# A change to a kernel

A Trainium2 kernel in raw Bass. Each change is traced through the code before it is run; then its result is given, and at the end why.

## The inputs

From the reference program:

~~~python
D_MODEL = 1024
BATCH = 1
SEQ = 1024
DEPTH = 1
DEC_BATCH = 8
DEC_SEQ = 1
PAST_LEN = 8192
PAGE_SIZE = 128
D_MIX = D_MODEL
C_A = D_MIX // 2
C_B = D_MIX - C_A
HEAD_A = 64
H_A = C_A // HEAD_A
LORA_DECAY = 32
LORA_AAA = 32
LORA_GATE = 96
N_SHIFT = 3 * C_A + LORA_DECAY + LORA_AAA + LORA_GATE
N_IN = N_SHIFT + 2 * C_B
SPLIT_A = (C_A, 2 * C_A, 3 * C_A, 3 * C_A + LORA_DECAY, 3 * C_A + LORA_DECAY + LORA_AAA)
CONV_W = 4
LRU_BLOCKS = 8
LRU_BW = C_B // LRU_BLOCKS
LRU_C = 8.0
N_GROUPS = 4
EXP_PER_GROUP = 4
N_EXPERTS = N_GROUPS * EXP_PER_GROUP
TOP_K = 2
D_EXPERT = 256
ALPHA = (2 * DEPTH) ** 0.25
BETA = (8 * DEPTH) ** -0.25
LN_EPS = 1e-5
GN_EPS = 64e-5
kernel_name = "hymba_rwkv7_rglru_hmoe_deepnorm_step"
~~~

The reference program's inputs, by name, type and shape:

~~~text
x_prompt: float32 [1, 1024, 1024]
x_sample: float32 [8, 1, 1024]
c_prompt: float32 [1, 1024]
c_sample: float32 [8, 1024]
state_wkv: float32 [1, 8, 8, 64, 64]
state_shift: float32 [1, 8, 1024]
state_conv: float32 [1, 8, 3, 512]
state_lru: float32 [1, 8, 512]
w_ada: float32 [1, 1024, 6144]
b_ada: float32 [1, 6144]
w_in: float32 [1, 1024, 2720]
mu_shift: float32 [1, 1696]
w0: float32 [1, 512]
w_decay_up: float32 [1, 32, 512]
a0: float32 [1, 512]
w_a_up: float32 [1, 32, 512]
w_g_up: float32 [1, 96, 512]
k_k: float32 [1, 512]
k_a: float32 [1, 512]
r_k: float32 [1, 8, 64]
lnx_gain: float32 [1, 512]
lnx_bias: float32 [1, 512]
conv_w: float32 [1, 4, 512]
conv_b: float32 [1, 512]
w_rgate: float32 [1, 8, 64, 64]
b_rgate: float32 [1, 512]
w_igate: float32 [1, 8, 64, 64]
b_igate: float32 [1, 512]
lru_lambda: float32 [1, 512]
w_out: float32 [1, 1024, 1024]
ln1_gain: float32 [1, 1024]
ln1_bias: float32 [1, 1024]
w_router_group: float32 [1, 1024, 4]
b_router_group: float32 [1, 4]
w_router_expert: float32 [1, 1024, 16]
b_router_expert: float32 [1, 16]
w_exp_gate: float32 [1, 16, 1024, 256]
w_exp_up: float32 [1, 16, 1024, 256]
w_exp_down: float32 [1, 16, 256, 1024]
ln2_gain: float32 [1, 1024]
ln2_bias: float32 [1, 1024]
~~~

## The kernel

This version passes the check below. Parts that the changes do not touch are left out, as marked.

~~~python
from contextlib import ExitStack
import numpy as np
import concourse.bass as bass
from concourse import mybir
ALU = mybir.AluOpType
ACT = mybir.ActivationFunctionType
F32 = mybir.dt.float32
I32 = mybir.dt.int32
U32 = mybir.dt.uint32
AX_X = mybir.AxisListType.X
P = 128
D_MODEL = 1024
KC = D_MODEL // P
SEQ = 1024
DEC = 8
NTOK = SEQ + DEC
NCOL = NTOK + DEC
NJ = 4
HEAD = 64
CHUNK = 64
HALF = 512
GRP = 256
PAD = 3
# ... lines 24 to 37 left out
class Signal:
    def __init__(self, ctx, nc, name):
        self.sem = ctx.enter_context(nc.semaphore(name))
        self.n = 0
    def on(self, ins, k=1):
        ins.then_inc(self.sem, k)
        self.n += k
# ... lines 45 to 50 stand in the diff
    h2_scr = nc.dram_tensor("h2_scr", (NTOK, D_MODEL), F32, kind="Internal").ap()
    slot_scr = nc.dram_tensor("slot_scr", (STEPS * P, D_MODEL), F32, kind="Internal").ap()
    with ExitStack() as ctx:
        def sb(name, shape, stack=ctx):
            return stack.enter_context(nc.sbuf_tensor(name, shape, F32))
        def sem(name):
            return ctx.enter_context(nc.semaphore(name))
        ps = ctx.enter_context(nc.psum_tensor("ps", [P, 8, 512], F32))
        arena = ctx.enter_context(nc.sbuf_tensor("arena", [P, ARENA], F32))
        at = [0]
        def take(n):
            at[0] += n
            assert at[0] <= ARENA
            return arena[:, at[0] - n:at[0]]
# ... lines 65 to 70 left out
        ident = take(P)
        blk_ones = take(P)
        blk_mean = take(P)
# ... lines 74 to 81 stand in the diff
        iota_t = take(STEPS + 1)
        falling = take(4)
        diff_s = take(DEC)
        tok_id = take(9)
        valid = take(9)
# ... lines 87 to 97 left out
        rs = take(1)
# ... lines 99 to 133 left out
        def names(*ns):
            return {n: sem(n) for n in ns}
        h = names("up_mm", "gate_mm", "k_turns", "bonus_mm", "y_turns",
# ... lines 137 to 147 stand in the diff
        SAMP = {}
        for who, steps in (("pe", ("s_up", "s_norm", "s_gates", "s_bonmm", "s_turn", "s_yturn", "s_mean", "s_var")),
# ... lines 150 to 196 left out
        chain_v = Signal(ctx, nc, "chain_v")
        chain_a = Signal(ctx, nc, "chain_a")
        chain_p = Signal(ctx, nc, "chain_p")
        pk, pr, pv, prec = (take(PAD + NCOL) for _ in range(4))
        pwa = take(PAD + NCOL)[0:64]
        pgd = take(PAD + NCOL)[0:96]
        win = v3(take(3 * KC * P), 3)
# ... lines 204 to 210 left out
        kept, ARs = [], []
        for n in range(2):
            o = (2 + 8 * n) * HALF
            kept.append([work[:, o + i * HALF:o + (i + 1) * HALF] for i in range(8)])
            ARs.append(work[:, o:o + 2 * HALF].rearrange("p (w t) -> p w t", w=2))
        GB = 5888
# ... lines 217 to 227 stand in the diff
                    nonlocal o
                    o += n
# ... lines 230 to 244 stand in the diff
                self.vb = take(512)
                self.vtok = self.vb[:, 0:256].rearrange("p (a t) -> p a t", a=2)
# ... lines 247 to 256 stand in the diff
                [grpb[:, NMOD * i:NMOD * (i + 1)] for i in range(2)])
        brow0 = grpb[:, 9984:9984 + 512]
        mrow0 = grpb[:, 10496:10496 + 512]
# ... lines 260 to 266 left out
        at[0] = base
# ... lines 268 to 307 left out
        at[0] = late
# ... lines 309 to 315 left out
        at[0] = late
# ... lines 317 to 330 left out
        V, A, T, G = nc.vector, nc.scalar, nc.tensor, nc.gpsimd
        HV = {**h, **g_, **samp}
# ... lines 333 to 340 left out
        def _(sp):
# ... lines 342 to 348 left out
            for n in range(3):
                sp.dma_start(win[:, n % 3, :], w_in[n]).then_inc(ld_win[n % 3], 16)
            def load_win(n):
                sp.wait_ge(win_mm, 3 * (n - 3 + 2) + 3)
                sp.dma_start(win[:, n % 3, :], w_in[n]).then_inc(ld_win[n % 3], 16)
# ... lines 354 to 357 left out
            for u in range(2 * KC):
# ... lines 359 to 362 left out
                if u == 10:
# ... lines 364 to 371 stand in the diff
                sp.dma_start(wout[:, k, :], w_out[k]).then_inc(ld_wout, 16)
            sp.wait_ge(HV["half_done"], 2 * NJ)
            sp.wait_ge(HV["y_out"], 4 * NJ)
# ... lines 375 to 418 left out
        def _(pool):
            def link(ins):
                chain_p.on(ins)
                pool.wait_ge(chain_p.sem, chain_p.n)
            def select(t, pattern, op, base, cm):
                link(G.affine_select(out=t, in_=t, compare_op=op, fill=0.0, base=base, pattern=pattern,
                                     channel_multiplier=cm))
            def same_block(t, size):
# ... lines 427 to 435 stand in the diff
                for dst, src in ((rg, w_rg), (ig, w_ig)):
                    r0 = slice(64 * n, 64 * n + 64)
                    pool.dma_start(dst[r0, :, r0], src[:, r0, :].rearrange("j c d -> c j d")).then_inc(ld_samp, 16)
            link(G.memset(ones, 1.0))
            link(G.memset(eps[:, 1:2], GN_EPS))
            G.memset(eps[:, 0:1], LN_EPS).then_inc(consts_ready, 1)
# ... lines 442 to 465 stand in the diff
            link(G.iota(iota_t, [[P, STEPS + 1]], base=0, channel_multiplier=0, allow_small_or_imprecise_dtypes=True))
            link(G.iota(tok_id, [[P, 9]], base=0, channel_multiplier=1, allow_small_or_imprecise_dtypes=True))
            link(G.iota(falling, [[-1, 4]], base=4, channel_multiplier=0, allow_small_or_imprecise_dtypes=True))
            select(valid[:, 8:9], [[1, 1]], ALU.is_ge, DEC - 1, -1)
            select(tok_id[:, 8:9], [[1, 1]], ALU.is_ge, DEC - 1, -1)
            G.tensor_scalar(blk_mean, blk_ones, 1.0 / HEAD, None, ALU.mult).then_inc(consts_ready, 1)
# ... lines 472 to 478 left out
            def mod_rows(r):
                pool.wait_ge(mod_out, r + 1)
                link(G.tensor_tensor(mrow[:, r, :], mrow[:, r, :], brow[:, r, :], ALU.add))
                for c in range(4):
                    n = ((0, 0, 2, 2), (1, 1, 3, 3))[r][c]
                    pool.dma_start(mod_scr[n, :, 512 * (c % 2):512 * (c % 2) + 512],
# ... lines 485 to 492 stand in the diff
            pool.wait_ge(win_mm, 3 * (5 * NJ + 2))
# ... lines 494 to 496 left out
            pool.wait_ge(HV["y_out"], 16)
# ... lines 498 to 503 left out
            for n, q in enumerate((0, 1, 2, 4, 5)):
                src = flat[q].rearrange("(r k) -> r k", k=HEAD).unsqueeze(1).to_broadcast([64, 2, HEAD])
                pool.dma_start(s_row[:, n, :], src).then_inc(HV["s_rows"], 16)
            pool.dma_start(s_vr, flat[3].rearrange("(r k) -> r k", k=32)).then_inc(HV["s_rows"], 16)
            def modulate(i):
                rt = TILES[i][1]
                src = rowb if i < 8 else rows_s
# ... lines 511 to 516 left out
                G.tensor_tensor(n2[0:rt, i % 2, :], n2[0:rt, i % 2, :], src[0:rt, 2, :], ALU.add).then_inc(h2_ready, 1)
# ... lines 518 to 543 left out
            def finish(i):
                rt = TILES[i][1]
                pool.wait_ge(y_normed, i + 1)
                G.tensor_tensor(fz[i][0:rt], fz[i][0:rt], lnr[0:rt, 3, :], ALU.add).then_inc(y_ready, 1)
# ... lines 548 to 559 left out
        def _(pe):
# ... lines 561 to 581 left out
            for m in range(4):
                tr_ = T.transpose(bank[6][:, P * m:P * m + P], mrow0[:, P * m:P * m + P], ident)
            tr_.then_inc(xn_turned, 1)
            pe.wait_ge(consts_ready, 3)
# ... lines 586 to 602 stand in the diff
                            pe.wait_ge(mod_out, 1)
                        pe.wait_ge(ld_ada[u % 2], 16 * (u // 2 + 1))
                        mod_mms(u % KC, ada[u % 2])
                    if beside:
                        beside(c)
# ... lines 608 to 613 left out
            project(0, lambda k: wlo[:, k, 0:64], 64)
            project(1, lambda k: wlo[:, k, 64:160], 96)
            pe.wait_ge(ld_const, 16 * 9)
# ... lines 617 to 626 stand in the diff
                    if c == 0:
# ... lines 628 to 636 left out
                    if c == 1:
                        pe.wait_ge(HV["ta_ready"], 2 * j + 2)
                        pe.wait_ge(HV["sq_ready"], 2 * j + 2)
                        for n in range(8):
# ... lines 641 to 646 stand in the diff
                            for hh in range(2):
                                mm = T.matmul(bank[4 + 2 * (n // 4)][HEAD * hh:HEAD * hh + HEAD, P * (n % 4):P * (n % 4) + P],
# ... lines 649 to 654 stand in the diff
                            pe.wait_ge(HV["gates_tanh"], 2 * j + hf + 1)
                            pe.wait_ge(HV["rkp_ready"], 2 * j + hf + 1)
                            T.matmul(bank[3 + 2 * hf], blk_ones, kept[hf][7], start=True,
# ... lines 658 to 672 stand in the diff
                    it = 2 * j + hf
                    t0 = PAD + hf * HALF
                    AR0, AR1, bb, k2, Bh, Kh, eP, rkp = kept[hf]
                    AR = ARs[hf]
                    def heads():
                        for hh in range(2):
                            for a in range(2):
                                yield hh, a, slice(HEAD * hh, HEAD * hh + HEAD)
                    def stage(g, name, waits, products):
                        gi = 2 * it + g
                        for w in waits:
                            pe.wait_ge(HV[w], gi + 1)
# ... lines 685 to 692 stand in the diff
                        return slice(grp[g].c0 + P * a, grp[g].c0 + P * a + P)
                    def grams(m, n, g, src):
                        q = grp[g]
# ... lines 696 to 698 left out
                        mm.then_inc(HV[("gram_b", "gram_k")[n]], 1)
# ... lines 700 to 703 left out
                    else:
                        pe.wait_ge(HV["y_roots"], 2 * it)
# ... lines 706 to 718 stand in the diff
                        v0 = PAD + m * HALF + q.c0
                        pe.wait_ge(HV["ak_out"], 4 * j + 2 * m + g + 1)
                        for a in range(2):
                            for b_, o, src in ((2, 0, AR0_[:, toks(g, a)]), (2, 256, Kh_[:, toks(g, a)]),
                                               (3, 0, pv[:, v0 + P * a:v0 + P * a + P]),
# ... lines 724 to 778 stand in the diff
                                q.btok[HEAD * c:HEAD * c + HEAD, a, :]) for a in range(2) for c in range(2)])
                    def y_products(g):
                        q = grp[g]
# ... lines 782 to 786 left out
                    def state_step(g, n):
                        q = grp[g]
                        gi = 2 * it + g
                        if n == 0:
                            pe.wait_ge(HV["tt_out"], gi + 1)
                            pe.wait_ge(HV["rh_out"], gi + 1)
# ... lines 793 to 804 left out
                        t_ = slice(P * a + HEAD * c, P * a + HEAD * c + HEAD)
                        T.matmul(q.bank(1)[:, t_], S[:, n % 2, :], q.rh[:, t_], start=False,
                                 stop=(n == 3), skip_group_check=True)
                        T.matmul(out, q.tt[:, c, a, :], S[:, n % 2, :], start=False, stop=True).then_inc(state_mm, 1)
# ... lines 809 to 814 left out
                    pe.wait_ge(HV["y_out"], 2 * it + 1)
# ... lines 816 to 821 left out
                    if hf == 0:
                        grams(1, 1, 0, kept[1][3])
                    state_step(1, 3)
# ... lines 825 to 833 stand in the diff
                        mm = T.matmul(bank[5][:, 2 * n:2 * n + 2], tmp[:, P * n:P * n + P], one_head(blk_mean),
# ... lines 835 to 840 left out
                    pe.wait_ge(HV["y_sums"], 2 * it + 2)
# ... lines 842 to 899 left out
            for i in range(1, 9):
                if i == 4:
                    pe.wait_ge(HV["s_yrow"], 16)
                    T.transpose(bank[7][:, 0:SN], s_yrow, ident[0:SN, 0:SN]).then_inc(SAMP["s_yturn"][0], 1)
# ... lines 904 to 996 left out
        def _(act):
            def link(ins):
                chain_a.on(ins)
                act.wait_ge(chain_a.sem, chain_a.n)
# ... lines 1001 to 1013 left out
            def turned_out(i):
                r0, rt = TILES[i]
                act.wait_ge(xn_turned, i + 1)
                A.activation(hT[:, 4:8, r0:r0 + rt],
                             ps[:, 1 + 2 * (i % 3), :].rearrange("p (k t) -> p k t", k=4)[:, :, 0:rt],
                             ACT.Copy).then_inc(ht_act, 1)
# ... lines 1020 to 1030 left out
            for k in HT_ACT:
                last = A.activation(hT[:, k, 0:SEQ], hT[:, k, 0:SEQ], ACT.Identity, bias=modT[:, k, 0:1],
                                    scale=modT[:, 8 + k, 0:1])
            last.then_inc(ht_act, 1)
            def chunk_out(n, c, dst, gate=None):
                c0, w = COLS[c]
                act.wait_ge(win_mm, 3 * n + c + 1)
                if gate is None:
                    A.activation(dst[:, PAD + c0:PAD + c0 + w], ps[0:dst.shape[0], c, 0:w], ACT.Copy).then_inc(win_out, 1)
# ... lines 1040 to 1044 left out
            def project_out(n, dst, beside=None, gate=None):
                for c in range(3):
                    chunk_out(n, c, dst, gate)
                    u = 3 * n + c
                    if u in (KC - 1, 2 * KC - 1):
                        act.wait_ge(mod_mm, KC + u + 1)
                        A.activation(mrow[:, u // KC, :], ps[:, 7, :], ACT.Copy).then_inc(mod_out, 1)
                    if beside:
                        beside(c)
# ... lines 1054 to 1059 left out
            for j in range(NJ):
                def decays_norms(c):
                    if c == 0:
                        for hf in range(2):
                            sq, lam, cum, eN, aa, kk = prep_bufs[hf]
# ... lines 1065 to 1076 left out
                    if c == 2:
                        for hf in range(2):
                            sq, lam, cum, eN, aa, kk = prep_bufs[hf]
                            act.wait_ge(HV["cum_ready"], 2 * j + hf + 1)
                            A.activation(kept[hf][6], cum, ACT.Exp)
                            A.activation(lam, lam, ACT.Exp)
                            A.activation(eN, cum, ACT.Exp, scale=-1.0).then_inc(HV["exp_ready"], 1)
# ... lines 1084 to 1092 stand in the diff
                    act.wait_ge(HV["gate_mm"], 2 * j + hf + 1)
                    link(A.activation(tr, ps[:, 3 + 2 * hf, :], ACT.Tanh, scale=0.5, bias=dcol(D_RG, j)))
# ... lines 1095 to 1104 left out
                for hf in range(2):
                    it = 2 * j + hf
                    eP = kept[hf][6]
# ... lines 1108 to 1115 stand in the diff
                        A.activation(q.vb, q.bank(3), ACT.Copy)
# ... lines 1117 to 1134 stand in the diff
                        A.activation(Y[:, q.c0:q.c0 + GRP], q.bank(1)[:, 0:GRP], ACT.Copy).then_inc(HV["y_out"], 1)
                        if g == 0 and hf and j < NJ - 1:
                            chunk_out(7 + 5 * j, 0, pk)
                    act.wait_ge(HV["y_sums"], 2 * it + 1)
# ... lines 1139 to 1141 left out
                    act.wait_ge(HV["y_turns"], 3 * it + 2)
# ... lines 1143 to 1145 left out
            def tile_act(dst, src, f, scale, bias):
                for j in range(NJ):
                    s_ = dcol(scale, j) if isinstance(scale, int) else scale
                    last = A.activation(dst[:, j, :], src(j), f, scale=s_, bias=dcol(bias, j))
# ... lines 1150 to 1155 left out
            A.activation(s_g, ps[:, 6, 0:SN].rearrange("p (j b) -> p j b", j=NJ), ACT.Copy).then_inc(SAMP["s_wa"][0], 1)
# ... lines 1157 to 1168 left out
            def h2t_copy(i):
# ... lines 1170 to 1173 left out
                for n in range(2):
                    last = A.activation(h2t[:, 4 * n:4 * n + 4, 0:rt],
                                        ps[:, 4 + n, :].rearrange("p (k t) -> p k t", k=4)[:, :, 0:rt], ACT.Copy)
                last.then_inc(h2t_out, 1)
# ... lines 1178 to 1197 left out
            def rows_copy(s, b):
                act.wait_ge(xg_turned, s + 1)
                A.activation(xgt[b].rearrange("p k t -> p (k t)"), ps[:, 0:2, :].rearrange("p b x -> p (b x)"),
                             ACT.Copy).then_inc(xgt_out, 1)
# ... lines 1202 to 1232 left out
            for i, (r0, rt) in enumerate(TILES):
                for a in range(2):
                    last = A.activation(wdiag[i][:, P * a:P * a + P], ident, ACT.Identity, scale=rt_s[5 + a][:, i:i + 1])
# ... lines 1236 to 1243 left out
        def _(dve):
            def link(ins):
                chain_v.on(ins)
                dve.wait_ge(chain_v.sem, chain_v.n)
            def lag(ins):
                chain_v.on(ins)
                dve.wait_ge(chain_v.sem, chain_v.n - 1)
# ... lines 1251 to 1255 left out
            TT, TS, STT = V.tensor_tensor, V.tensor_scalar, V.scalar_tensor_tensor
# ... lines 1257 to 1314 left out
            V.memset(rs, 0.0).then_inc(lora_shifted, 1)
            dve.wait_ge(lora_tanh, 2)
            done(TS(pgd[:, PAD:S1], pgd[:, PAD:S1], 0.5, 0.5, ALU.mult, ALU.add), lora_ready, 1)
            for j in range(NJ):
                def shift_tile(q, b_, mu):
# ... lines 1320 to 1323 left out
                    for o, n, before_, d_ in parts:
                        dst = psm[:, q, j, :] if n == DEC else b_[:, o:o + n]
                        last = STT(out=dst, in0=d_, scalar=pcol(mu, j), in1=b_[:, o:o + n], op0=ALU.mult, op1=ALU.add)
# ... lines 1327 to 1338 left out
                for n1, cols, sq, lam, cum, eN, aa, kk, AR0, AR1, bb, k2, Bh, Kh, eP, rkp in halves:
                    dve.wait_ge(HV["ta_ready"], n1)
# ... lines 1341 to 1358 left out
                for n1, cols, sq, lam, cum, eN, aa, kk, AR0, AR1, bb, k2, Bh, Kh, eP, rkp in halves:
                    lag(TT(bb, kk, aa, ALU.mult))
                for n1, cols, sq, lam, cum, eN, aa, kk, AR0, AR1, bb, k2, Bh, Kh, eP, rkp in halves:
# ... lines 1362 to 1368 stand in the diff
                link(shift_tile(1, pr, MU_R))
                for n1, cols, sq, lam, cum, eN, aa, kk, AR0, AR1, bb, k2, Bh, Kh, eP, rkp in halves:
# ... lines 1371 to 1405 left out
                for n in range(2):
                    o = PAD + n * HALF
                    dve.wait_ge(HV["bonus_mm"], 2 * j + n + 1)
                    TT(kept[n][7], ps[:, 3 + 2 * n, :], pv[:, o:o + HALF], ALU.mult).then_inc(HV["bonus_out"], 1)
# ... lines 1410 to 1418 left out
                for n, (xc, tr, ti, t2, hs) in enumerate(lru_bufs):
                    y_ = yT[:, NJ + j, HALF * n:HALF * n + HALF]
                    last = TT(y_, hs, y_, ALU.mult)
                done(last, HV["prep_done"], j + 1)
                for hf in range(2):
                    it = 2 * j + hf
                    n1 = it + 1
# ... lines 1426 to 1435 stand in the diff
                        TT(q.dtg.rearrange("p h a w t -> p (h a) (w t)"),
                           banks2(gi % 2, 0, 512).rearrange("p b (a x) -> p (b a) x", a=2),
                           mask_dt.rearrange("p w t -> p (w t)").unsqueeze(1).to_broadcast([P, 4, 256]),
                           ALU.mult).then_inc(HV["dt_out"], 1)
                    def strict_k(gi):
                        q = grp[gi % 2]
                        dve.wait_ge(HV["gram_k"], gi + 1)
                        TT(q.ak.rearrange("p h a w t -> p (h a) (w t)"),
# ... lines 1444 to 1452 stand in the diff
                        strict_k(2 * it)
                    else:
# ... lines 1455 to 1481 stand in the diff
                        dve.wait_ge(HV["rt_mm"], gi)
                        TT(q.rh, AR1[:, q.c0:q.c0 + GRP], q.bank(0)[:, 0:GRP], ALU.add).then_inc(HV["rh_out"], 1)
                        link(TT(q.tt, banks2(g, 2, 256).rearrange("p c (a t) -> p c a t", a=2),
                                blk_ones.unsqueeze(1).unsqueeze(1).to_broadcast([P, 2, 2, P]), ALU.mult))
                        for n in range(4):
                            t_ = q.tt[:, n % 2, n // 2, :]
                            end = q.c0 + CHUNK * n + CHUNK - 1
                            last = STT(out=t_, in0=ident, scalar=eP[:, end:end + 1], in1=t_, op0=ALU.mult, op1=ALU.add)
                        last.then_inc(HV["tt_out"], 1)
                    def next_state(g, n):
                        dve.wait_ge(state_mm, 4 * (2 * it + g) + n + 1)
# ... lines 1493 to 1507 left out
                    dve.wait_ge(HV["y_turns"], 3 * it + 1)
                    TT(Y, Y, ps[:, 4, :], ALU.subtract).then_inc(HV["y_sums"], 1)
                    if hf:
                        dve.wait_ge(state_out, 8 * (it + 1))
                        lag(V.tensor_copy(sfin[:, j, :], S[:, 0, :]))
                    dve.wait_ge(HV["y_roots"], 2 * it + 2)
                    V.reciprocal(gnorm, gnorm).then_inc(HV["y_sums"], 1)
                    parts = [slice(GRP * g, GRP * g + GRP) for g in range(2)]
                    dve.wait_ge(HV["y_turns"], 3 * it + 3)
# ... lines 1517 to 1764 left out
def kernel(x_prompt, x_sample, c_prompt, c_sample, state_wkv, state_shift, state_conv, state_lru,
# ... lines 1766 to 1773 left out
    def rows(w):
# ... lines 1775 to 1781 left out
    at = {"k": ca, "r": 0, "v": 2 * ca, "rec": sh + ca, "gate": sh}
# ... lines 1783 to 1838 left out
~~~

## The check

Each version is built for the chip and then run in the instruction-level simulator with its race detector on. The run must end, and the outputs must be finite and agree with the reference within bounds. A version can fail by a data race, a semaphore race, a deadlock, NaN or inf, wrong values, a read of memory that it has not written, or a refusal by the build. The simulator fills memory that was never written with NaN and refuses most reads of bytes that still belong to an earlier tile. The race detector takes semaphore waits and drains, with what follows from them, as order. Queue order serves between TensorE's matmuls and transposes, except in the row-tile case below; on another engine it does not order a compute instruction's write after an earlier compute instruction's read, whatever the distance. It also counts as data races, when nothing orders them, two engines on one PSUM bank and 32-partition quadrant, reads included; two matmuls from different row tiles of one tiling mode into one bank and quadrant; and two Pool instructions in which different Q7 cores both read or both write the same 16 partitions, the cores being counted from each operand's start partition. A wait on an engine's compute instruction covers its earlier compute instructions. Most reads of SBUF or PSUM bytes last written under another tensor's name are refused, padding included.

## Change 1, to the kernel above

~~~diff
--- before.py
+++ after.py
@@ -45,6 +45,7 @@
 def build(nc, x_all, c_t, shift_t, wkv0, conv0, lru0, state_conv, w_ada, b_ada, w_in, w_lo, prm, mu_lo,
           w_wa_up, w_g_up, w_rg, w_ig, w_out, ln_rows, w_rt, b_rt, w_gu, w_dn,
           y_all, wkvp_o, wkvs_o, shift_o, conv_o, convs_o, lru_o):
+    lane_scr = nc.dram_tensor("lane_scr", (64, 1024), F32, kind="Internal").ap()
     q_scr = nc.dram_tensor("q_scr", (6, 32, P), F32, kind="Internal").ap()
     y_scr = nc.dram_tensor("y_scr", (32, P), F32, kind="Internal").ap()
     mod_scr = nc.dram_tensor("mod_scr", (4, 9, D_MODEL), F32, kind="Internal").ap()
@@ -74,8 +75,6 @@
         ones = take(P)
         mask_dt = v3(take(2 * P), 2)
         mask_ak = v3(take(2 * P), 2)
-        mask_d = take(P)
-        mask_e = take(P)
         before = take(P)
         iota_p = take(P)
         iota_s = take(STEPS)
@@ -137,11 +136,11 @@
                   "ta_ready", "sq_ready", "nrm_ready", "exp_ready", "gates_tanh",
                   "lru_exp", "lru_mult", "kinv_ready", "conv_ready", "cum_ready", "q_ready",
                   "rkp_ready", "prep_done", "shifted", "bonus_out", "y_sums", "y_roots", "half_done")
-        g_ = names("gram_b", "gram_k", "gram_l", "turned", "akv_mm", "d2_mm", "p2_mm", "p3_mm", "p4_mm",
-                   "f_mm", "z1_mm", "z2_mm", "rt_mm",
-                   "dt_out", "ak_out", "de_out", "tok_out", "akv_out", "d2_out", "d4_out", "d8_out",
-                   "p1_out", "p2_out", "p3_out", "nt_out", "f_out", "z0_out", "f2_out", "z1_out",
-                   "z2_out", "rh_out", "tt_out", "y_out")
+        g_ = names("gram_b", "gram_k", "gram_d", "turned", "akv_mm", "u_mm", "w_mm", "z_mm", "rt_mm",
+                   "bb_ready", "dt_out", "ak_out", "d_out", "tok_out", "akv_out", "solved",
+                   "u_out", "w_out", "z_out", "rh_out", "tt_out", "y_out")
+        lane_in = sem("lane_in")
+        p_in = sem("p_in")
         state_mm = sem("state_mm")
         state_out = sem("state_out")
         s_zero = sem("s_zero")
@@ -217,11 +216,16 @@
         grpb = take(2 * GB)
         gbuf = [grpb[:, i * HALF:(i + 1) * HALF] for i in range(22)]
         lru_bufs = [gbuf[5 * n:5 * n + 5] for n in range(2)]
-        prep_bufs = [gbuf[10 + 6 * n:16 + 6 * n] for n in range(2)]
+        prep_bufs = [[gbuf[10 + 5 * n], gbuf[11 + 5 * n], gbuf[12 + 5 * n], gbuf[20 + n], gbuf[13 + 5 * n], gbuf[14 + 5 * n]]
+                     for n in range(2)]
+        pinv_flat = grpb[:, 5120:7168]
+        lanes = grpb[0:64, 7168:8192]
+        lane_tmp = grpb[0:64, 8192:8448]
+        diag = grpb[:, 8192:10240]
         wlo = grpb[:, 4096:4096 + KC * 160].rearrange("p (k m) -> p k m", k=KC)
         class Grp:
             def __init__(self, g):
-                o = g * GB
+                o = (0, 8448)[g]
                 self.c0 = g * GRP
                 self.b = 4 * g
                 def take(n):
@@ -230,15 +234,6 @@
                     return grpb[:, o - n:o]
                 self.dtg = take(1024).rearrange("p (h a w t) -> p h a w t", h=2, a=2, w=2)
                 self.ak = take(1024).rearrange("p (h a w t) -> p h a w t", h=2, a=2, w=2)
-                self.ab_flat = take(1024)
-                self.a = self.ab_flat[:, 0:512].rearrange("p (h a t) -> p h a t", h=2, a=2)
-                self.bt = self.ab_flat[:, 512:1024].rearrange("p (h a t) -> p h a t", h=2, a=2)
-                d = take(512)
-                self.d = d.rearrange("p (h a t) -> p h a t", h=2, a=2)
-                self.tt = d.rearrange("p (c a t) -> p c a t", c=2, a=2)
-                self.e = take(512).rearrange("p (h a t) -> p h a t", h=2, a=2)
-                self.p_flat = take(512)
-                self.p = self.p_flat.rearrange("p (h a t) -> p h a t", h=2, a=2)
                 self.z_flat = take(512)
                 self.z = self.z_flat.rearrange("p (w a h t) -> p w a h t", w=2, a=2, h=2)
                 self.zt = self.z_flat.rearrange("p (w a t) -> p w a t", w=2, a=2)
@@ -247,10 +242,20 @@
                 self.btok = self.vb[:, 256:512].rearrange("p (a t) -> p a t", a=2)
                 self.kflat = take(256)
                 self.ktok = self.kflat.rearrange("p (a t) -> p a t", a=2)
-                self.rh = self.p_flat[:, 0:256]
+                o = (7168, 3328)[g]
+                self.tt = take(512).rearrange("p (c a t) -> p c a t", c=2, a=2)
+                self.rh = take(256)
+                self.u_flat = take(512)
+                self.u = self.u_flat.rearrange("p (w a h t) -> p w a h t", w=2, a=2, h=2)
             def bank(self, i):
                 return ps[:, self.b + i, :]
         grp = [Grp(0), Grp(1)]
+        def pinv(hf, g):
+            return pinv_flat[:, 1024 * hf:1024 * hf + 1024].rearrange("p (h g a t) -> p g h a t", h=2, g=2, a=2)[:, g]
+        def diag_block(t, b):
+            return t[32 * b:32 * b + 32, :].rearrange("s (u t) -> s u t", t=P)[:, :, 32 * b:32 * b + 32]
+        def lane_block(b):
+            return lane_scr[16 * b:16 * b + 16, :].rearrange("u (s t) -> s u t", t=32)
         yT_flat = arena[:, yT_at:yT_at + KC * NTOK]
         ada0 = ([yT_flat[:, NMOD * i:NMOD * (i + 1)] for i in range(4)] +
                 [work[:, 5 * D_MODEL + NMOD * i:5 * D_MODEL + NMOD * (i + 1)] for i in range(2)] +
@@ -364,8 +369,25 @@
                     load_win(3)
                 if u == 13:
                     load_win(4)
-            for n in range(5, 5 * NJ):
-                load_win(n)
+            for j in range(NJ):
+                if j < NJ - 1:
+                    load_win(5 * j + 5)
+                sp.wait_ge(HV["d_out"], 4 * j + 4)
+                for b in range(4):
+                    sp.dma_start(lane_block(b), diag_block(diag, b)).then_inc(lane_in, 16)
+                sp.wait_ge(lane_in, 80 * j + 64)
+                sp.dma_start(lanes, lane_scr).then_inc(lane_in, 16)
+                if j < NJ - 1:
+                    load_win(5 * j + 6)
+                    load_win(5 * j + 7)
+                sp.wait_ge(HV["solved"], j + 1)
+                sp.dma_start(lane_scr, lanes).then_inc(p_in, 16)
+                sp.wait_ge(p_in, 80 * j + 16)
+                for b in range(4):
+                    sp.dma_start(diag_block(pinv_flat, b), lane_block(b)).then_inc(p_in, 16)
+                if j < NJ - 1:
+                    load_win(5 * j + 8)
+                    load_win(5 * j + 9)
             sp.wait_ge(win_mm, 3 * (5 * NJ + 2))
             sp.wait_ge(outs, 16 * 5)
             for k in range(KC):
@@ -427,9 +449,9 @@
                 v = t.rearrange("p (n c) -> p n c", c=size)
                 select(v, [[-size, P // size], [0, size]], ALU.is_ge, 0, 1)
                 select(v, [[size, P // size], [0, size]], ALU.is_ge, size - 1, -1)
-            def later_block(t, size):
+            def earlier_block(t, size):
                 v = t.rearrange("p (n c) -> p n c", c=size)
-                select(v, [[-size, P // size], [0, size]], ALU.is_ge, -size, 1)
+                select(v, [[size, P // size], [0, size]], ALU.is_gt, 0, -1)
             for t in (rg, ig):
                 link(G.memset(t, 0.0))
             for n in range(2):
@@ -442,24 +464,20 @@
             link(G.memset(ident, 1.0))
             G.affine_select(out=ident, in_=ident, compare_op=ALU.is_equal, fill=0.0, base=0, pattern=[[-1, P]],
                             channel_multiplier=1).then_inc(consts_ready, 1)
-            for t in (blk_ones, mask_dt[:, 0], mask_dt[:, 1], mask_ak[:, 0], mask_d, mask_e, before, valid):
+            for t in (blk_ones, mask_dt[:, 0], mask_dt[:, 1], mask_ak[:, 0], before, valid):
                 link(G.memset(t, 1.0))
             link(G.memset(reset, 1.0))
             link(G.memset(reset.rearrange("p (c t) -> p c t", t=CHUNK)[:, :, 0:1], 0.0))
             for t in (pk, pr, pv, prec, pwa, pgd):
                 link(G.memset(t[:, 0:PAD], 0.0))
             same_block(blk_ones, HEAD)
-            same_block(mask_dt[:, 0], 16)
-            select(mask_dt[:, 0], [[1, P]], ALU.is_gt, 0, -1)
+            same_block(mask_dt[:, 0], CHUNK)
+            earlier_block(mask_dt[:, 0], 32)
             same_block(mask_dt[:, 1], CHUNK)
             select(mask_dt[:, 1], [[1, P]], ALU.is_ge, 0, -1)
             same_block(mask_ak[:, 0], CHUNK)
             select(mask_ak[:, 0], [[1, P]], ALU.is_gt, 0, -1)
             link(G.tensor_copy(mask_ak[:, 1], mask_dt[:, 1]))
-            same_block(mask_d, 16)
-            select(mask_d, [[-1, P]], ALU.is_gt, 0, 1)
-            same_block(mask_e, CHUNK)
-            later_block(mask_e, 16)
             select(before, [[1, P]], ALU.is_gt, 0, -1)
             link(G.iota(iota_p, [[1, P]], base=0, channel_multiplier=0, allow_small_or_imprecise_dtypes=True))
             link(G.iota(iota_s, [[1, STEPS]], base=0, channel_multiplier=0, allow_small_or_imprecise_dtypes=True))
@@ -485,8 +503,23 @@
                                    mrow[32 * c:32 * c + 9, r, :]).then_inc(row_stored, 16)
             mod_rows(0)
             for j in range(NJ):
+                pool.wait_ge(HV["bb_ready"], j + 1)
+                link(G.memset(pinv_flat, 0.0))
                 pool.wait_ge(win_out, 6 + 15 * j + 9)
                 pool.dma_start(conv_o[j], prec[:, PAD + SEQ - 3:PAD + NTOK]).then_inc(outs, 16)
+                pool.wait_ge(lane_in, 80 * (j + 1))
+                m = lanes.rearrange("l (s t) -> l s t", t=32)
+                select(m, [[-1, 32], [1, 32]], ALU.is_gt, 0, 0)
+                link(G.memset(lanes[:, 0:1024:33], 1.0))
+                for k in range(1, 31):
+                    w = 31 - k
+                    prod = lane_tmp[:, 0:k * w].rearrange("l (s t) -> l s t", t=w)
+                    link(G.tensor_tensor(prod, m[:, 0:k, k:k + 1].to_broadcast([64, k, w]),
+                                         m[:, k:k + 1, k + 1:32].to_broadcast([64, k, w]), ALU.mult))
+                    last = G.tensor_tensor(m[:, 0:k, k + 1:32], m[:, 0:k, k + 1:32], prod, ALU.add)
+                    if k < 30:
+                        link(last)
+                last.then_inc(HV["solved"], 1)
                 if j == 0:
                     mod_rows(1)
                     pool.wait_ge(row_stored, 16 * 8)
@@ -586,17 +619,19 @@
             pe.wait_ge(ht_dve, 10)
             pe.wait_ge(ht_act, 10)
             pe.wait_ge(ld_prev, 16)
-            def project_chunk(n, c, lhs, rows):
+            def project_chunk(n, c, lhs, rows, amid=None):
                 c0, w = COLS[c]
                 if n:
                     pe.wait_ge(win_out, 3 * (n - 1) + c + 1)
                 for k in range(KC):
+                    if k == KC // 2 and amid:
+                        amid(c)
                     mm = T.matmul(ps[0:rows, c, 0:w], lhs(k), hT[:, k, c0:c0 + w],
                                   start=(k == 0), stop=(k == KC - 1))
                 mm.then_inc(win_mm, 1)
-            def project(n, lhs, rows, beside=None):
+            def project(n, lhs, rows, beside=None, amid=None):
                 for c in range(3):
-                    project_chunk(n, c, lhs, rows)
+                    project_chunk(n, c, lhs, rows, amid)
                     u = 3 * n + c
                     if u < 2 * KC:
                         if u == KC:
@@ -617,10 +652,10 @@
             pe.wait_ge(ld_samp, 16 * 4)
             for j in range(NJ):
                 js = slice(P * j, P * j + P)
-                def project_tile(q, beside=None):
+                def project_tile(q, beside=None, amid=None):
                     n = 5 * j + q
                     pe.wait_ge(ld_win[n % 3], 16 * (n // 3 + 1))
-                    project(n + 2, lambda k: win[:, n % 3, P * k:P * k + P], P, beside)
+                    project(n + 2, lambda k: win[:, n % 3, P * k:P * k + P], P, beside, amid)
                 def one_head(t):
                     return t.rearrange("p (h c) -> p h c", c=HEAD)[:, :, 0]
                 def norms(c):
@@ -641,6 +676,7 @@
                             mm = T.matmul(bank[3][:, 2 * n:2 * n + 2], prep_bufs[n // 4][0][:, P * (n % 4):P * (n % 4) + P],
                                           one_head(blk_ones), start=True, stop=True)
                         mm.then_inc(HV["k_turns"], 1)
+                def spread(c):
                     if c == 2:
                         pe.wait_ge(HV["kinv_ready"], j + 1)
                         for n in range(8):
@@ -649,6 +685,18 @@
                                               knorm[:, 2 * n + hh:2 * n + hh + 1].to_broadcast([P, HEAD]), ident,
                                               start=True, stop=True)
                         mm.then_inc(HV["k_turns"], 1)
+                def diagonals(c):
+                    if c == 0:
+                        pe.wait_ge(HV["bb_ready"], j + 1)
+                        for hf in range(2):
+                            for n in range(4):
+                                t_ = slice(P * n, P * n + P)
+                                for hh in range(2):
+                                    r = slice(HEAD * hh, HEAD * hh + HEAD)
+                                    mm = T.matmul(bank[3 + 2 * hf + hh][:, t_], kept[hf][2][r, t_], kept[hf][0][r, t_],
+                                                  start=True, stop=True)
+                                    if n == 3:
+                                        mm.then_inc(HV["gram_d"], 1)
                 def bonuses(c):
                     if c == 0:
                         for hf in range(2):
@@ -658,15 +706,17 @@
                                      stop=True).then_inc(HV["bonus_mm"], 1)
                 if j == 0:
                     project_tile(0)
-                project_tile(1, norms)
-                project_tile(2)
+                project_tile(1, norms, spread)
+                project_tile(2, diagonals)
                 project_tile(3)
                 for hf in range(2):
                     xc = lru_bufs[hf][0]
                     pe.wait_ge(HV["conv_ready"], 2 * j + hf + 1)
+                    pe.wait_ge(HV["d_out"], 4 * j + 4)
                     T.matmul(bank[3 + 2 * hf], rg[:, j, :], xc, start=True, stop=True)
                     T.matmul(bank[4 + 2 * hf], ig[:, j, :], xc, start=True, stop=True).then_inc(HV["gate_mm"], 1)
                 project_tile(4, bonuses)
+                pe.wait_ge(lane_in, 80 * (j + 1))
                 pe.wait_ge(HV["bonus_out"], 2 * j + 2)
                 pe.wait_ge(win_out, 3 * (5 * j + 7))
                 for hf in range(2):
@@ -685,8 +735,6 @@
                         for out, lhs, rhs in products:
                             mm = T.matmul(out, lhs, rhs, start=True, stop=True)
                         mm.then_inc(HV[name], 1)
-                    def unit(g, b):
-                        return grp[g].bank(b).rearrange("p (h a t) -> p h a t", h=2, a=2)
                     def zunit(g, b):
                         return grp[g].bank(b).rearrange("p (w a h t) -> p w a h t", w=2, a=2, h=2)
                     def toks(g, a):
@@ -706,13 +754,6 @@
                         grams(1, 0, 1, bb)
                         pe.wait_ge(HV["half_done"], it)
                     grams(hf, 1, 1, k2)
-                    def gram_a(m, g):
-                        AR0_, bb_ = kept[m][0], kept[m][2]
-                        pe.wait_ge(HV["dt_out"], 4 * j + 2 * m + g + 1)
-                        for hh, a, r in heads():
-                            mm = T.matmul(grp[g].bank(hh)[:, P * a:P * a + P], AR0_[r, toks(g, a)], bb_[r, toks(g, a)],
-                                          start=True, stop=True)
-                        mm.then_inc(HV["gram_l"], 1)
                     def turn(m, g):
                         q = grp[g]
                         AR0_, Bh_, Kh_ = kept[m][0], kept[m][4], kept[m][5]
@@ -724,55 +765,31 @@
                                                (3, 256, Bh_[:, toks(g, a)])):
                                 mm = T.transpose(q.bank(b_)[:, o + P * a:o + P * a + P], src, ident)
                         mm.then_inc(HV["turned"], 1)
-                    for g in range(hf, 2):
-                        gram_a(hf, g)
                     if hf == 0:
                         pe.wait_ge(HV["prep_done"], j + 1)
                     for g in range(hf, 2):
                         turn(hf, g)
                     for g in range(2):
                         q = grp[g]
-                        stage(g, "d2_mm", ("de_out",),
-                              [(unit(g, 0)[:, hh, a], q.dtg[:, hh, a, 0, :], q.d[:, hh, a]) for hh, a, r in heads()] +
-                              [(unit(g, 1)[:, hh, a], q.d[:, hh, a], q.dtg[:, hh, a, 0, :]) for hh, a, r in heads()])
-                    for g in range(2):
-                        q = grp[g]
                         stage(g, "akv_mm", ("tok_out",),
                               [(q.bank(3)[:, P * a + HEAD * hh:P * a + HEAD * hh + HEAD], q.ak[:, hh, a, 0, :],
                                 q.vtok[:, a, HEAD * hh:HEAD * hh + HEAD]) for hh, a, r in heads()])
+                    pe.wait_ge(p_in, 80 * (j + 1))
                     for g in range(2):
                         q = grp[g]
-                        stage(g, "p2_mm", ("d2_out", "p1_out"),
-                              [(unit(g, 2)[:, hh, a], q.a[:, hh, a], q.p[:, hh, a]) for hh, a, r in heads()] +
-                              [(unit(g, 0)[:, hh, a], q.bt[:, hh, a], q.a[:, hh, a]) for hh, a, r in heads()] +
-                              [(unit(g, 1)[:, hh, a], q.a[:, hh, a], q.bt[:, hh, a]) for hh, a, r in heads()])
+                        stage(g, "u_mm", ("dt_out", "akv_out"),
+                              [(zunit(g, 0)[:, :, a, hh], pinv(hf, g)[:, hh, a], q.z[:, :, a, hh]) for hh, a, r in heads()])
                     for g in range(2):
                         q = grp[g]
-                        stage(g, "p3_mm", ("d4_out", "p2_out"),
-                              [(unit(g, 2)[:, hh, a], q.a[:, hh, a], q.p[:, hh, a]) for hh, a, r in heads()] +
-                              [(unit(g, 0)[:, hh, a], q.bt[:, hh, a], q.a[:, hh, a]) for hh, a, r in heads()])
+                        stage(g, "w_mm", ("u_out",),
+                              [(zunit(g, 1)[:, :, a, hh], q.dtg[:, hh, a, 0, :], q.u[:, :, a, hh]) for hh, a, r in heads()])
                     for g in range(2):
                         q = grp[g]
-                        stage(g, "p4_mm", ("d8_out", "p3_out"),
-                              [(unit(g, 2)[:, hh, a], q.a[:, hh, a], q.p[:, hh, a]) for hh, a, r in heads()])
+                        stage(g, "z_mm", ("w_out",),
+                              [(zunit(g, 2)[:, :, a, hh], pinv(hf, g)[:, hh, a], q.z[:, :, a, hh]) for hh, a, r in heads()])
                     for g in range(2):
                         q = grp[g]
-                        stage(g, "f_mm", ("nt_out", "akv_out"),
-                              [(unit(g, 0)[:, hh, a], q.p[:, hh, a], q.e[:, hh, a]) for hh, a, r in heads()] +
-                              [(unit(g, 1)[:, hh, a], q.e[:, hh, a], q.p[:, hh, a]) for hh, a, r in heads()] +
-                              [(zunit(g, 2)[:, :, a, hh], q.p[:, hh, a], q.z[:, :, a, hh]) for hh, a, r in heads()])
-                    for g in range(2):
-                        q = grp[g]
-                        stage(g, "z1_mm", ("f_out", "z0_out"),
-                              [(unit(g, 0)[:, hh, a], q.a[:, hh, a], q.bt[:, hh, a]) for hh, a, r in heads()] +
-                              [(zunit(g, 2)[:, :, a, hh], q.bt[:, hh, a], q.z[:, :, a, hh]) for hh, a, r in heads()])
-                    for g in range(2):
-                        q = grp[g]
-                        stage(g, "z2_mm", ("f2_out", "z1_out"),
-                              [(zunit(g, 1)[:, :, a, hh], q.a[:, hh, a], q.z[:, :, a, hh]) for hh, a, r in heads()])
-                    for g in range(2):
-                        q = grp[g]
-                        stage(g, "rt_mm", ("z2_out",),
+                        stage(g, "rt_mm", ("z_out",),
                               [(q.bank(0)[r, P * a:P * a + P], q.z[:, 0, a, hh, :], q.dtg[:, hh, a, 1, :])
                                for hh, a, r in heads()] +
                               [(q.bank(2 + c)[:, P * a:P * a + P], q.zt[HEAD * c:HEAD * c + HEAD, 0, a, :],
@@ -825,9 +842,7 @@
                     T.matmul(bank[6], g_up[:, js], pgd[:, t0:t0 + HALF], start=True, stop=True)
                     pe.wait_ge(HV["y_out"], 2 * it + 2)
                     T.matmul(bank[4], blk_mean, Y, start=True, stop=True).then_inc(HV["y_turns"], 1)
-                    if hf == 0:
-                        gram_a(1, 0)
-                    elif j < NJ - 1:
+                    if hf and j < NJ - 1:
                         keys_chunk(j + 1, 1)
                     pe.wait_ge(HV["y_roots"], 2 * it + 1)
                     for n in range(4):
@@ -1084,9 +1099,14 @@
                 if j == 0:
                     project_out(2, pk)
                 project_out(3 + 5 * j, pr, decays_norms)
+                def diagonals_out(c):
+                    if c == 0:
+                        for n in range(4):
+                            act.wait_ge(HV["gram_d"], 4 * j + n + 1)
+                            A.activation(diag[:, 512 * n:512 * n + 512], ps[:, 3 + n, :], ACT.Copy).then_inc(HV["d_out"], 1)
                 if j:
                     act.wait_ge(outs, 16 * (2 + j))
-                project_out(4 + 5 * j, prec)
+                project_out(4 + 5 * j, prec, diagonals_out)
                 project_out(5 + 5 * j, pv)
                 for hf in range(2):
                     xc, tr, ti, t2, hs = lru_bufs[hf]
@@ -1108,8 +1128,6 @@
                     def out(g, name, wait, dst, src):
                         act.wait_ge(HV[wait], 2 * it + g + 1)
                         A.activation(dst, src, ACT.Copy).then_inc(HV[name], 1)
-                    def two(g, b):
-                        return ps[:, 4 * g + b:4 * g + b + 2, :].rearrange("p b x -> p (b x)")
                     for g in range(2):
                         q = grp[g]
                         act.wait_ge(HV["turned"], 2 * it + g + 1)
@@ -1117,18 +1135,12 @@
                         A.activation(q.kflat, q.bank(2)[:, 256:512], ACT.Copy)
                         A.activation(q.z_flat[:, 0:256], q.bank(2)[:, 0:256], ACT.Copy).then_inc(HV["tok_out"], 1)
                     for g in range(2):
-                        out(g, "d2_out", "d2_mm", grp[g].ab_flat, two(g, 0))
-                    for g in range(2):
                         q = grp[g]
                         out(g, "akv_out", "akv_mm", q.z_flat[:, 256:512], q.bank(3)[:, 0:256])
                     for g in range(2):
-                        out(g, "d4_out", "p2_mm", grp[g].ab_flat, two(g, 0))
+                        out(g, "u_out", "u_mm", grp[g].u_flat, grp[g].bank(0))
                     for g in range(2):
-                        out(g, "d8_out", "p3_mm", grp[g].ab_flat[:, 0:512], grp[g].bank(0))
-                    for g in range(2):
-                        out(g, "f_out", "f_mm", grp[g].ab_flat, two(g, 0))
-                    for g in range(2):
-                        out(g, "f2_out", "z1_mm", grp[g].ab_flat[:, 0:512], grp[g].bank(0))
+                        out(g, "z_out", "z_mm", grp[g].z_flat, grp[g].bank(2))
                     for g in range(2):
                         q = grp[g]
                         act.wait_ge(state_mm, 4 * (2 * it + g + 1))
@@ -1362,7 +1374,9 @@
                     dve.wait_ge(HV["exp_ready"], n1)
                     lag(STT(out=AR0, in0=kk, scalar=-1.0, in1=lam, op0=ALU.mult, op1=ALU.mult))
                 for n1, cols, sq, lam, cum, eN, aa, kk, AR0, AR1, bb, k2, Bh, Kh, eP, rkp in halves:
-                    lag(TT(bb, bb, eN, ALU.mult))
+                    chain_v.on(TT(bb, bb, eN, ALU.mult))
+                    dve.wait_ge(chain_v.sem, chain_v.n - (n1 % 2))
+                V.memset(rs, 0.0).then_inc(HV["bb_ready"], 1)
                 for n1, cols, sq, lam, cum, eN, aa, kk, AR0, AR1, bb, k2, Bh, Kh, eP, rkp in halves:
                     lag(TT(chunks(Bh), chunks(bb), ends(eP), ALU.mult))
                 dve.wait_ge(win_out, 6 + 15 * j + 6)
@@ -1426,10 +1440,6 @@
                     AR0, AR1, bb, k2, Bh, Kh, eP, rkp = kept[hf]
                     def banks2(g, b_, w):
                         return ps[:, 4 * g + b_:4 * g + b_ + 2, 0:w]
-                    def four(m):
-                        return m.unsqueeze(1).to_broadcast([P, 4, P])
-                    def v4(ap):
-                        return ap.rearrange("p h a t -> p (h a) t")
                     def strict_b(gi):
                         q = grp[gi % 2]
                         dve.wait_ge(HV["gram_b"], gi + 1)
@@ -1444,9 +1454,6 @@
                            banks2(gi % 2, 2, 512).rearrange("p b (a x) -> p (b a) x", a=2),
                            mask_ak.rearrange("p w t -> p (w t)").unsqueeze(1).to_broadcast([P, 4, 256]),
                            ALU.mult).then_inc(HV["ak_out"], 1)
-                        dve.wait_ge(HV["dt_out"], gi + 1)
-                        TT(v4(q.p), q.dtg[:, :, :, 0, :].rearrange("p h a t -> p (h a) t"), four(ident),
-                           ALU.add).then_inc(HV["p1_out"], 1)
                     if hf == 0:
                         strict_b(2 * it)
                         strict_b(2 * it + 1)
@@ -1455,27 +1462,8 @@
                         strict_b(2 * it + 1)
                     strict_k(2 * it + 1)
                     for g in range(2):
-                        q = grp[g]
-                        gi = 2 * it + g + 1
-                        dve.wait_ge(HV["gram_l"], gi)
-                        src = banks2(g, 0, 256).rearrange("p b (a t) -> p b a t", a=2)
-                        m4 = [m.unsqueeze(1).unsqueeze(1).to_broadcast([P, 2, 2, P]) for m in (mask_d, mask_e)]
-                        TT(q.d, src, m4[0], ALU.mult)
-                        TT(q.e, src, m4[1], ALU.mult).then_inc(HV["de_out"], 1)
-                    for mm_, out_, b_ in (("p2_mm", "p2_out", 2), ("p3_mm", "p3_out", 2), ("p4_mm", "nt_out", 2)):
-                        for g in range(2):
-                            gi = 2 * it + g + 1
-                            dve.wait_ge(HV[mm_], gi)
-                            TT(grp[g].p_flat, grp[g].p_flat, grp[g].bank(b_), ALU.add).then_inc(HV[out_], 1)
-                    for g in range(2):
-                        gi = 2 * it + g + 1
-                        dve.wait_ge(HV["f_mm"], gi)
-                        V.tensor_copy(grp[g].z_flat, grp[g].bank(2)).then_inc(HV["z0_out"], 1)
-                    for mm_, out_, b_ in (("z1_mm", "z1_out", 2), ("z2_mm", "z2_out", 1)):
-                        for g in range(2):
-                            gi = 2 * it + g + 1
-                            dve.wait_ge(HV[mm_], gi)
-                            TT(grp[g].z_flat, grp[g].z_flat, grp[g].bank(b_), ALU.add).then_inc(HV[out_], 1)
+                        dve.wait_ge(HV["w_mm"], 2 * it + g + 1)
+                        TT(grp[g].z_flat, grp[g].z_flat, grp[g].bank(1), ALU.add).then_inc(HV["w_out"], 1)
                     def transitions(g):
                         q = grp[g]
                         gi = 2 * it + g + 1
~~~

### Trace

1. Hunks in order.
   - A DRAM scratch `lane_scr` (64, 1024) is added. `mask_d` and `mask_e` go. Semaphores `gram_d`, `bb_ready`, `d_out`, `solved`, `lane_in`, `p_in` and the u/w/z ones replace the doubling chain.
   - `prep_bufs` is permuted. `pinv_flat`, `lanes`, `lane_tmp` and `diag` are laid in `grpb`, and `Grp` is laid out afresh.
   - SP gets a per-`j` DMA round trip. Pool gets `earlier_block`, a new `mask_dt[:, 0]` and a 30-step elimination.
   - PE gets `amid`, `spread`, `diagonals`, a `d_out` wait before the gates, two lane waits and the stages u, w, z. `gram_a` goes.
   - ACT gets `diagonals_out` and new evacuations. DVE gets `bb_ready` and one add.

2. Layout. `grpb` holds 11776 columns.
   - Grp 0 first part: 1024+1024+512+512+256 = 3328, so 0..3328. Grp 1: 8448..11776, exactly the end.
   - Second parts of 1280: grp 0 at 7168..8448, grp 1 at 3328..4608.
   - `pinv_flat` 5120..7168, `lanes` 7168..8192, `diag` 8192..10240. No pair live in the group phase overlaps, since lanes, diag and `lane_tmp` must be dead by then (step 6).
   - `lane_tmp` needs k*(31-k), at most 15*16 = 240 of 256.

3. Prep overlap. Half 0 is sq, lam, cum, eN, aa, kk = gbuf 10, 11, 12, 20, 13, 14; half 1 is 15, 16, 17, 21, 18, 19. `pinv_flat` covers gbuf 10..13, `lanes` 14 and 15, `diag` 16..19. Both eN sit at 10240..11264, outside all three. Is anything but eN read after `bb_ready`? The printed tail reads `bb` and `eP` for Bh. Lines 1371 to 1405 are left out, and a late aa or kk read would be there. Nothing printed shows one.

4. Does `bb_ready` cover both halves? `n1` is 2j+1, then 2j+2. The wait is `chain_v.n - 1` for the odd one and `chain_v.n` for the even one, so the final wait is full and covers AR0 and both bb before `V.memset(rs, 0.0)`. The earlier `rs` memset is covered as well. This closes.

5. Diagonal grams. Bank 3+2*hf+hh gives hh 0 in banks 3 and 5, hh 1 in banks 4 and 6. Different row tiles therefore never share a bank, the hazard the Trainium skill's PSUM page warns of. Banks 4 and 6 held the spread norms, which DVE consumed before bb. Bank 3 held the norm sums, consumed for kinv. ACT reads banks 3..6 after each `gram_d` (4j+1..4j+4). PE writes the gates there only after `d_out >= 4j+4`. Closed.

6. SP and DMA counts, j=0: four block stores take `lane_in` to 64, SP waits 64, the load takes it to 80. Pool and PE wait for 80. After `solved` 1, `p_in` goes to 16, is waited for, then four loads reach 80, which PE waits for before `u_mm`. For j=3 the values are 304, 320, 256 and 320. Every wait needs all increments issued so far, and the next round's increments follow `d_out`, which depends on PE having passed the old waits. Thus grp 1's `dtg` over diag comes after `lane_in`, and `tt`, `rh`, `u` over lanes come after `p_in`.

7. Block mapping. In `diag`, u = 4*(2hf+hh)+tile, tile = 2g+a. `pinv` splits each 1024 as (h g a t), the same u. Both DMA sides are [32, 16, 32], with SBUF partitions in dim 0 only, and lane = 16b+u < 64. The memset of `pinv_flat` is linked before `solved`, so the off-block zeros precede the loads.

8. Elimination. The select keeps t-s > 0, and `lanes[:, 0:1024:33]` hits 0, 33, ..., 1023, 32 entries. At k=1, w=30: row 0 gains m[0,1]*m[1,2:32]. At k=15, w=16. At k=30, w=1. Column k is final when used and row k is still raw, so the result is P = I + P·D. Each step is linked except the last, which carries `solved`. Every Pool operand starts at partition 0, and both inputs are SBUF.

9. Algebra. `earlier_block(…, 32)` keeps 32n-p > 0 inside the 64-token chunk, the off-diagonal block E. u = Pᵀz, w = Eᵀu, z = Pᵀ(z+w). Block one gives P1ᵀz1, and block two gives P2ᵀ(z2+Eᵀx1), exactly the two-block solve.

10. Group stages and PSUM. u goes to bank 0 after `dt_out` and `akv_out`. w goes to bank 1, whose gram was read under `dt_out`. z goes to bank 2 after the ACT reads. `rt_mm` writes 0, 2, 3 after `z_out`, and ACT read u in bank 0 earlier. `state_step` uses bank 1, read by DVE before `w_out`, which `z_mm` waited for. The starts clear bits only, and each output is one complete product. DVE's in-place add on `z_flat` follows `w_mm`, hence the ACT writes through `u_out`. `u_flat` is rewritten only after the next `u_mm`, past its `w_mm` reader.

11. Is there a cycle in the window loads? `load_win(5)` needs `win_mm` 15, tile 2 complete. That needs the bb chain, not SP. `load_win(6)` and `load_win(7)` need 18 and 21, and PE reaches both before its `lane_in` wait once `d_out` is set, which ACT gives after PE's `gram_d`. `load_win(8)` needs 24, tile 5, run by `keys_chunk` in the group phase after `p_in`. `load_win(9)` needs 27, tile 6, already loaded. Load 10 then needs tile 7, loaded too. No cycle.

12. Does `spread` in the middle of chunk 2 stall? It waits `kinv_ready`. The ACT block printed for `c == 2` supplies `exp_ready`, which DVE waits for only after bb = kk*aa. The norm roots lie in ACT lines left out before that block, so before chunk 2. Its output banks 4 and 6 do not touch the open group in bank 2.

13. Pool order: `conv_o[j]` is still issued before the elimination, so ACT's `outs` wait for the next `prec` can be met. `mod_rows(1)` merely comes later; where its rows live is left out.

14. Next-`j` reuse: ACT and DVE write the prep buffers only after waiting on `state_mm` for both groups, past every read of `pinv`, `tt` and `u`.

15. Weighing: no printed line gives a fault. The riskiest access is Pool's and ACT's overwriting of the prep buffers, closed by the full chain wait before `bb_ready` together with eN's move, as far as the printed lines reach. The forecast is a pass.

Verdict before the run: it passes the check (chance of passing: 77 in 100).

### Result

The version passed the check. It also gave the right result on a Trainium2 chip.

## Why change 1 passed

A near version failed with a data race:

~~~text
PsumBankConflict: PSUM bank conflict (core 0): PE WRITE(ps) and the earlier PE WRITE(ps) both use PSUM bank 3, partitions 0-31, and nothing orders them: the earlier instruction is PE instruction #294 and engine PE is only synchronized with PE instructions through #276. PSUM collision: two Tensor Engine matmuls from different row tiles (stationary operands at SBUF partitions 0 and 64, tiling mode 64x128) write the same PSUM bank quadrant (partitions 0-127 and 0-127) without ordering. The PE array runs different row tiles of one tiling mode concurrently; on trn2 this is NRT error 1004 (PSUM_COLLISION) at 4 or more fp32 columns per matmul and silently wrong sums at 1-2 columns.
[cut]
~~~

From that version to this one:

~~~diff
--- before.py
+++ after.py
@@ -252,6 +252,5 @@
         grp = [Grp(0), Grp(1)]
         def pinv(hf, g):
-            o = 512 * (2 * hf + g)
-            return pinv_flat[:, o:o + 512].rearrange("p (h a t) -> p h a t", h=2, a=2)
+            return pinv_flat[:, 1024 * hf:1024 * hf + 1024].rearrange("p (h g a t) -> p g h a t", h=2, g=2, a=2)[:, g]
         def diag_block(t, b):
             return t[32 * b:32 * b + 32, :].rearrange("s (u t) -> s u t", t=P)[:, :, 32 * b:32 * b + 32]
@@ -690,12 +689,13 @@
                     if c == 0:
                         pe.wait_ge(HV["bb_ready"], j + 1)
-                        for n in range(4):
-                            for hh in range(2):
-                                for a in range(2):
+                        for hf in range(2):
+                            for n in range(4):
+                                t_ = slice(P * n, P * n + P)
+                                for hh in range(2):
                                     r = slice(HEAD * hh, HEAD * hh + HEAD)
-                                    t_ = slice(GRP * (n % 2) + P * a, GRP * (n % 2) + P * a + P)
-                                    mm = T.matmul(bank[3 + n][:, P * (2 * hh + a):P * (2 * hh + a) + P],
-                                                  kept[n // 2][2][r, t_], kept[n // 2][0][r, t_], start=True, stop=True)
-                            mm.then_inc(HV["gram_d"], 1)
+                                    mm = T.matmul(bank[3 + 2 * hf + hh][:, t_], kept[hf][2][r, t_], kept[hf][0][r, t_],
+                                                  start=True, stop=True)
+                                    if n == 3:
+                                        mm.then_inc(HV["gram_d"], 1)
                 def bonuses(c):
                     if c == 0:
~~~

The place most easily broken is `diagonals`. Each matmul contracts over `r = slice(HEAD * hh, HEAD * hh + HEAD)`, so its operands start at SBUF partition 0 or 64: two row tiles of one 64x128 mode. The deciding rule, in the message and the Trainium skill's PSUM page, is that matmuls of different row tiles of one tiling mode must not write one bank and quadrant unordered, and queue order does not count there.

The near version wrote `bank[3 + n][:, P * (2 * hh + a):...]`. At n=0 both heads went to bank 3 in disjoint columns, with no wait between them. The message names bank 3 and partitions 0 and 64; the pair is likely an hh=0 and an hh=1 product of n=0.

This version writes `bank[3 + 2 * hf + hh][:, t_]`. Head 0 uses banks 3 and 5 and head 1 uses banks 4 and 6, so each bank sees one row tile. The last product of each bank (n == 3) raises `gram_d`, and ACT copies that bank. The gates, full-height matmuls into the same four banks, wait for `d_out >= 4j+4`.

The move reorders `diag` to u = 4*(2hf+hh) + 2g + a. The new `pinv` view `(h g a t)` reads back that order, so the inverses still meet their own heads.

The trace in hindsight. Step 5 decided it: it placed hh 0 in banks 3 and 5 and hh 1 in banks 4 and 6, and named the row-tile hazard that the near version met. Step 7 closed the matching index order. The recounts hold: `grpb` ends at 11776, `lane_tmp` needs 240 of 256, and for j=3 `lane_in` reaches 304 and 320 and `p_in` 256 and 320. 

Steps 3, 12 and 13 said that they rest on left-out lines (late reads of aa or kk, the norm roots, the rows of `mod_rows`). Step 5's DVE reads of the norms and step 14's reuse order rest partly on such lines too. The pass settles these doubts for the simulator run; the chip run shows a right result only.

To carry over. When per-head products that contract over 64 partitions are batched into shared PSUM banks, check that no bank and quadrant receives both heads' row tiles without a wait between them, and that the reader's view follows the resulting bank order.
